# A change to a kernel

A Trainium2 kernel in Tile for eight cores. Each change is traced through the code before it is run; then its result is given, and at the end why.

## The inputs

From the reference program:

~~~python
D_MODEL = 1024
BATCH = 1
SEQ = 1024
DEPTH = 1
N_MEM = 256
ML_HEADS = 4
ML_DIM = 1024
ML_HEAD_DIM = ML_DIM // ML_HEADS
ML_CHUNK = 128
HG_EXPAND = 128
HG_DIM = 1024
HG_HEADS = HG_DIM // HG_EXPAND
HG_VDIM = HG_DIM // HG_HEADS
HG_CHUNK = 64
X_HEADS = 4
X_HEAD_DIM = D_MODEL // X_HEADS
D_FF = 2816
CONV_W = 3
EPS = 1e-6
IN_SPLITS = (2 * ML_DIM, ML_DIM, ML_DIM, 4 * ML_HEADS,
             HG_DIM, HG_DIM, HG_DIM, HG_DIM, HG_DIM,
             D_MODEL, D_MODEL)
IN_DIM = 4 * ML_DIM + 4 * ML_HEADS + 5 * HG_DIM + 2 * D_MODEL
kernel_name = "hybrid_mlstm_hgrn2_gated_merge_encoder"
_drawn_inputs = setup_float32
def setup_float32(seed: int = 0) -> dict:
    key = jax.random.key(0)
    ks = jax.random.split(key, 26)
    f32 = jnp.float32
    def nrm(k, shape, scale):
        return jax.random.normal(k, shape, f32) * scale
    def gain(k, shape):
        return 1.0 + 0.02 * jax.random.normal(k, shape, f32)
    fbias_mask = jnp.array([0.0, 1.0, 0.0, 1.0], f32)[:, None]
    ml_gate_b = (fbias_mask * jnp.linspace(3.0, 6.0, ML_HEADS, dtype=f32)[None, :])[None] \
        + nrm(ks[6], (DEPTH, 4, ML_HEADS), 0.1)
    return {
        "x": nrm(ks[0], (BATCH, SEQ, D_MODEL), 1.0),
        "mem": nrm(ks[1], (BATCH, N_MEM, D_MODEL), 1.0),
        "norm_mix_g": gain(ks[2], (DEPTH, D_MODEL)),
        "w_in": nrm(ks[3], (DEPTH, D_MODEL, IN_DIM), D_MODEL ** -0.5),
        "ml_conv_w": nrm(ks[4], (DEPTH, CONV_W, 2 * ML_DIM), CONV_W ** -0.5),
        "ml_conv_b": nrm(ks[5], (DEPTH, 2 * ML_DIM), 0.02),
        "ml_gate_b": ml_gate_b,
        "ml_norm_g": gain(ks[7], (DEPTH, ML_DIM)),
        "hg_lb": nrm(ks[8], (2, DEPTH + 1, HG_DIM), 0.1),
        "hg_norm_g": gain(ks[9], (DEPTH, HG_DIM)),
        "w_branch_m": nrm(ks[10], (DEPTH, ML_DIM, D_MODEL), ML_DIM ** -0.5),
        "w_branch_h": nrm(ks[11], (DEPTH, HG_DIM, D_MODEL), HG_DIM ** -0.5),
        "w_out": nrm(ks[12], (DEPTH, D_MODEL, D_MODEL), D_MODEL ** -0.5),
        "norm_x_g": gain(ks[13], (DEPTH, D_MODEL)),
        "norm_mem_g": gain(ks[14], (DEPTH, D_MODEL)),
        "w_q_x": nrm(ks[15], (DEPTH, D_MODEL, D_MODEL), D_MODEL ** -0.5),
        "w_kv_x": nrm(ks[16], (DEPTH, D_MODEL, 2 * D_MODEL), D_MODEL ** -0.5),
        "w_o_x": nrm(ks[17], (DEPTH, D_MODEL, D_MODEL), D_MODEL ** -0.5),
        "norm_ffn_g": gain(ks[18], (DEPTH, D_MODEL)),
        "w_up": nrm(ks[19], (DEPTH, D_MODEL, 2 * D_FF), D_MODEL ** -0.5),
        "ffn_conv_w": nrm(ks[20], (DEPTH, CONV_W, D_FF), CONV_W ** -0.5),
        "ffn_conv_b": nrm(ks[21], (DEPTH, D_FF), 0.02),
        "w_down": nrm(ks[22], (DEPTH, D_FF, D_MODEL), D_FF ** -0.5),
        "norm_final_g": gain(ks[23], (D_MODEL,)),
    }
def setup_float32(seed=0):
    import zlib
    import numpy as np
    out = dict(_drawn_inputs(seed))
    spreads = {}
    factors = {'norm_mix_g': 3.933,
     'ml_conv_b': 64.0,
     'ml_norm_g': 21.671,
     'hg_lb': 8.0,
     'hg_norm_g': 8.0,
     'norm_x_g': 8.0,
     'norm_mem_g': 8.0,
     'norm_ffn_g': 14.424,
     'ffn_conv_b': 19.316,
     'norm_final_g': 8.441}
    for name, (base, spread) in spreads.items():
        noise = np.random.default_rng([zlib.crc32(name.encode()), seed]).standard_normal(out[name].shape)
        drawn = base * np.exp(spread * noise) if base else spread * noise
        out[name] = __import__('jax').numpy.asarray(drawn.astype(out[name].dtype))
    for name, factor in factors.items():
        out[name] = (out[name] * factor).astype(out[name].dtype)
    return out
def setup_inputs():
    return {k: jnp.asarray(v).astype(jnp.bfloat16) for k, v in setup_float32(0).items()}
~~~

## The kernel

This version passes the check below. Parts that the changes do not touch are left out, as marked.

~~~python
from concourse import mybir
import concourse.bass as bass
from concourse.masks import make_identity
from concourse.replica_groups import get_cc_xor_peer_info
F = mybir.dt.float32
B = mybir.dt.bfloat16
H = mybir.dt.float16
I32 = mybir.dt.int32
A = mybir.AluOpType
AF = mybir.ActivationFunctionType
AX = mybir.AxisListType
ALL8 = ("core_a", "core_b", "hbm")
GRP = [list(range(8))]
EPS = 1e-6
NEG = -1.0e30
def input_shard_spec():
    return {
        "ml_norm_g": (None, ("core_a", "core_b")),
        "hg_norm_g": (None, ALL8),
        "hg_lb": (None, None, ALL8),
    }
class K:
    pass
def rsqrt_pool(g, out, v):
    g.nc.gpsimd.tensor_tensor(out, v, g.mhalf[:, 0 : out.shape[1]], A.pow)
def setup_consts(g):
    nc, cp = g.nc, g.cp
    g.idb = cp.tile([128, 128], B, name="idb")
    make_identity(nc, g.idb[:])
    g.idh = cp.tile([128, 128], H, name="idh")
    make_identity(nc, g.idh[:])
    g.idf = cp.tile([128, 128], F, name="idf")
    make_identity(nc, g.idf[:])
    g.mhalf = cp.tile([128, 16], F, name="mhalf")
    nc.vector.memset(g.mhalf[:], -0.5)
    g.onesf = cp.tile([128, 128], F, name="onesf")
    nc.vector.memset(g.onesf[:], 1.0)
    g.onesh = cp.tile([128, 128], H, name="onesh")
    nc.vector.memset(g.onesh[:], 1.0)
    g.onesb = cp.tile([128, 1], B, name="onesb")
    nc.vector.memset(g.onesb[:], 1.0)
    g.le = cp.tile([128, 128], F, name="le")
    g.ge = cp.tile([128, 128], F, name="ge")
    nc.gpsimd.affine_select(out=g.le[:], in_=g.onesf[:], pattern=[[1, 128]], compare_op=A.is_ge, fill=0.0, base=0, channel_multiplier=-1)
    nc.gpsimd.affine_select(out=g.ge[:], in_=g.onesf[:], pattern=[[-1, 128]], compare_op=A.is_ge, fill=0.0, base=0, channel_multiplier=1)
    g.zrow = cp.tile([128, 1], F, name="zrow")
    nc.vector.memset(g.zrow[:], 0.0)
    off = g.vpar * 64
    g.sel = cp.tile([40, 8], F, name="sel")
# ... lines 50 to 52 left out
    g.esel = cp.tile([128, 64], F, name="esel")
    nc.vector.tensor_copy(g.esel[:], g.idf[:, bass.ds(off, 64)])
    g.mown = []
    for d, m in ((0, g.le), (1, g.ge)):
        t = cp.tile([128, 64], F, name=f"mown{d}")
        nc.vector.tensor_scalar(t[:], m[:, bass.ds(off, 64)], -NEG, NEG, A.mult, A.add)
        g.mown.append(t)
def load_params(g, part):
    nc, cp, ins = g.nc, g.cp, g.ins
    v = lambda n: ins[n].rearrange("a (r c) -> (a r) c", c=128)
    if part == 0:
        rowa = cp.tile([8, 128], B, name="rowa")
# ... lines 65 to 67 left out
        t = cp.tile([128, 8], F, name="gmix")
# ... lines 69 to 71 left out
    if part == 1:
        g.rows = rows = cp.tile([78, 128], B, name="rows")
# ... lines 74 to 78 left out
        g.gb = cp.tile([128, 16], B, name="gb")
        nc.sync.dma_start(out=g.gb[:], in_=ins["ml_gate_b"].rearrange("a g h -> a (g h)").to_broadcast([128, 16]))
        g.hgn = cp.tile([128, 128], B, name="hgn")
        nc.sync.dma_start(out=g.hgn[:], in_=ins["hg_norm_g"][:, :].to_broadcast([128, 128]))
        return
    g.frow = cp.tile([104, 128], B, name="frow")
# ... lines 85 to 88 left out
def make_params(g, part):
# ... lines 90 to 94 left out
    p = cp.tile([128, n], F, name=f"prm{part}")
# ... lines 96 to 101 left out
    g.lb = cp.tile([128, 2], F, name="lb")
    dlt = cp.tile([128, 2], F, name="dlt")
# ... lines 104 to 106 left out
    g.olb = cp.tile([128, 2], F, name="olb")
    nc.vector.tensor_scalar(g.olb[:], g.lb[:], -1.0, 1.0, A.mult, A.add)
    g.nolb = cp.tile([128, 2], F, name="nolb")
    nc.vector.tensor_scalar(g.nolb[:], g.lb[:], 1.0, -1.0, A.mult, A.add)
    g.cw = cp.tile([128, 2, 4, 2], F, name="cw")
    g.mln = cp.tile([128, 2], F, name="mln")
    cw = p[:, 6:70].rearrange("p (j i r) -> p i j r", i=2, r=8)
    for r, (tile_i, half) in enumerate(((g.vpid, g.vpar), (g.vhd * 2 + (1 - g.vpar), 1 - g.vpar))):
        nc.vector.tensor_copy(g.cw[:, :, :, r : r + 1], cw[:, :, :, bass.ds(tile_i, 1)])
        nc.vector.tensor_copy(g.mln[:, r : r + 1], p[:, 4:6][:, bass.ds(half, 1)])
    g.ng["mem"] = p[:, 70:78]
def norm_stats(g, tiles, pool, jt=("t2k", 2)):
    nc = g.nc
    n = len(tiles)
    ss = pool.tile([128, n], F, tag="nss", bufs=4, name="nss")
    rs = pool.tile([128, n], F, tag="nrs", bufs=4, name="nrs")
    for i, t in enumerate(tiles):
        jk = pool.tile([128, 1024], B, tag=jt[0], bufs=jt[1], name=jt[0])
# ... lines 125 to 131 left out
def norm_scale(g, tiles, rs, pool, xt=("xh", 8)):
    nc = g.nc
    xn = []
    for i, t in enumerate(tiles):
        xh = pool.tile([128, 1024], H, tag=xt[0], bufs=xt[1], name=xt[0])
        nc.vector.tensor_scalar(xh[:], t, rs[:, i : i + 1], None, A.mult)
        xn.append(xh)
    return xn
def norm_cols(g, xn, dst, gain, ptag="ps"):
# ... lines 141 to 143 left out
    for k0 in range(0, 8, kk):
        pt = ps_tile(g, ptag)
        pb = pt[:].bitcast(H).rearrange("p (k t) -> p k t", k=kk)
        for k in range(k0, k0 + kk):
            for i, t in enumerate(xn):
                nc.tensor.transpose(pb[:, k - k0, i * 128 : (i + 1) * 128], t[:, k * 128 : (k + 1) * 128], g.idh[:])
        for k in range(k0, k0 + kk):
            if k % 2 == 0:
                nc.vector.tensor_scalar(dst(k), pb[:, k - k0], gain[:, k : k + 1], None, A.mult)
            else:
                nc.scalar.activation(dst(k), pb[:, k - k0], AF.Copy, scale=gain[:, k : k + 1])
def ps_tile(g, tag="ps"):
    return g.pp.tile([128, 512], F, tag=tag, bufs=g.psb[tag], name=tag)
def proj_T(g, w, c0, rhs_of, n, tag="ps"):
    pt = ps_tile(g, tag)
    for k in range(8):
        g.nc.tensor.matmul(pt[:, 0:n], w[:, k, c0 : c0 + 128], rhs_of(k), start=k == 0, stop=k == 7)
    return pt
def kernel(tc, ins, outs):
    nc = tc.nc
    g = K()
    g.nc, g.tc, g.ins, g.outs = nc, tc, ins, outs
    g.spid = nc.sync.partition_id()
    g.vpid = nc.vector.partition_id()
    g.apid = nc.scalar.partition_id()
    g.shd = g.spid // 2
    g.vhd = g.vpid // 2
    g.vpar = g.vpid % 2
    g.tpar = nc.tensor.partition_id() % 2
    with tc.sbuf_pool(name="cp", bufs=1) as cp, tc.sbuf_pool(name="wp", bufs=2) as wp:
        g.cp, g.wp = cp, wp
        g.kvr = cp.tile([128, 8, 512], H, name="kvr")
        g.rg = cp.tile([128, 8, 256], H, name="rg")
        g.rym = cp.tile([128, 8, 128], H, name="rym")
        g.gate = cp.tile([1, 1, 1], F, name="gate")
        g.ryh = cp.tile([128, 8, 128], H, name="ryh")
        g.W = {}
        g.w2cm = None
        g.w4cm = tc.sbuf_pool(name="w4p", bufs=4, side="right", reuse_waits="tile")
        g.w4p = g.w4cm.__enter__()
        phase1(g)
        phase2(g)
        g.w2cm.__exit__(None, None, None)
        g.e_cm.__exit__(None, None, None)
        g.w4cm.__exit__(None, None, None)
def phase1(g):
    nc, tc, ins = g.nc, g.tc, g.ins
    with tc.psum_pool(name="pp1", bufs=6) as pp, tc.sbuf_pool(name="p1", bufs=1) as p1:
        g.pp, g.p1 = pp, p1
        g.psb = {"ps": 3, "h": 2, "g": 1}
        z_cm = tc.sbuf_pool(name="zp", bufs=1, side="right")
        zp = z_cm.__enter__()
        g.zp = zp
        x_cm = tc.sbuf_pool(name="xp", bufs=1)
        xp = x_cm.__enter__()
        g.xp = xp
        xt = []
        for i in range(4):
            t = xp.tile([128, 2, 1024], B, tag="xt", bufs=4, name="xt")
            nc.sync.dma_start(out=t[:], in_=ins["x"][0, i * 256 : (i + 1) * 256, :].rearrange("(b p) c -> p b c", p=128))
            xt += [t[:, 0], t[:, 1]]
        setup_consts(g)
        load_params(g, 0)
        win = ins["w_in"][0].rearrange("(k p) c -> p k c", p=128)
        c128 = g.spid * 128
        def wload(src, tag, bufs, w, pool=zp):
            t = pool.tile([128, 8, w], B, tag=tag, bufs=bufs, name=tag)
            o = 0
            for s, n in src:
                nc.sync.dma_start(out=t[:, :, o : o + n], in_=s)
                o += n
            return t
        wff = wload([(win[:, :, bass.ds(c128 + 5136, 128)], 128)], "w2", 2, 128, xp)
        wfb = wload([(win[:, :, bass.ds(c128 + 6160, 128)], 128)], "w2", 2, 128, xp)
        wg = wload([(win[:, :, 4096:4112], 16)], "wg", 1, 16)
        whq = wload([(win[:, :, bass.ds(c128 + 4112, 128)], 128)], "w4", 4, 128, g.w4p)
        load_params(g, 1)
        wig = wload([(win[:, :, bass.ds(c128 + 7184, 128)], 128), (win[:, :, bass.ds(c128 + 8208, 128)], 128)], "w4", 4, 256, g.w4p)
        oth = (g.shd * 2 + (1 - g.spid % 2)) * 128
        wk = wload([(win[:, :, bass.ds(c128 + 1024, 128)], 128), (win[:, :, bass.ds(c128 + 2048, 128)], 128)], "w4", 4, 256, g.w4p)
        wq = wload([(win[:, :, bass.ds(c128, 128)], 128), (win[:, :, bass.ds(oth, 128)], 128)], "w4", 4, 256, g.w4p)
        wgt = wload([(win[:, :, bass.ds(c128 + 9232, 128)], 128), (win[:, :, bass.ds(c128 + 10256, 128)], 128)], "w4", 4, 256, g.w4p)
        wo = wload([(win[:, :, bass.ds(c128 + 3072, 128)], 128), (win[:, :, bass.ds(oth + 3072, 128)], 128)], "w4", 4, 256, g.w4p)
        wkvs = ins["w_kv_x"][0].rearrange("(k p) c -> p k c", p=128)
        wkv = wload([(wkvs[:, :, bass.ds(c128, 128)], 128), (wkvs[:, :, bass.ds(c128 + 1024, 128)], 128)], "w4", 4, 256, g.w4p)
        load_params(g, 2)
        for n in ("w_branch_m", "w_branch_h"):
            load_w(g, n, g.wp)
        t_cm = tc.sbuf_pool(name="tp", bufs=1, side="right")
        tp = t_cm.__enter__()
        g.tp = tp
        z = zp.tile([128, 8, 1096], H, name="z")
        nc.gpsimd.memset(z[:, :, 0:1], 0.0)
        nc.gpsimd.memset(z[:, :, 1025:1096], 0.0)
        sig = [xp.tile([128, 1024], F, tag="xt", bufs=4, name="xt") for _ in range(2)]
        for hh in range(2):
            tiles = xt[hh * 4 : hh * 4 + 4]
            norm_cols(g, norm_scale(g, tiles, norm_stats(g, tiles, xp), xp), lambda k: z[:, k, 1 + hh * 512 : 513 + hh * 512], g.ng["mix"])
            for s, w in zip(sig, (wff, wfb)):
                pt = proj_T(g, w, 0, lambda k: z[:, k, 1 + hh * 512 : 513 + hh * 512], 512)
                nc.scalar.activation(s[:, hh * 512 : hh * 512 + 512], pt[:], AF.Sigmoid)
        make_params(g, 1)
        off = g.tpar * 64
        zq = [z[:, k, bass.ds(off, 1024)].rearrange("p (s t) -> p s t", t=128) for k in range(8)]
        gp = ps_tile(g)
        for b in range(8):
            for k in range(8):
                nc.tensor.matmul(gp[:, b * 16 : b * 16 + 16], z[:, k, 1 + b * 128 : 129 + b * 128], wg[:, k, :], start=k == 0, stop=k == 7)
        g4 = p1.tile([128, 8, 4], F, name="g4")
        gpv = gp[:, 0:128].rearrange("p (b q h) -> p b q h", b=8, q=4)
        gbv = g.gb[:].rearrange("p (q h) -> p q h", q=4)
        nc.vector.tensor_tensor(g4[:], gpv[:, :, :, bass.ds(g.vhd, 1)].rearrange("p b q h -> p b (q h)"), gbv[:, :, bass.ds(g.vhd, 1)].rearrange("p q h -> p (q h)").unsqueeze(1).to_broadcast([128, 8, 4]), A.add)
        xg = g4[:].rearrange("p b (d q) -> p q d b", q=2)
        ax = p1.tile([128, 2, 8], F, name="ax")
        nc.vector.scalar_tensor_tensor(ax[:], xg[:, 1], -1.0, xg[:, 1], A.mult, A.max)
        sg = p1.tile([128, 2, 8], F, name="sg")
        nc.scalar.activation(sg[:], ax[:], AF.Sigmoid)
        lsg = p1.tile([128, 2, 8], F, name="lsg")
        nc.scalar.activation(lsg[:], sg[:], AF.Ln)
        lf = p1.tile([128, 2, 8], F, name="lf")
        nc.vector.scalar_tensor_tensor(lf[:], xg[:, 1], 0.0, lsg[:], A.min, A.add)
        Pf, kh = [], []
        for d in range(2):
            s = sig[d]
            kk = p1.tile([128, 1024], H, name=f"kh{d}")
            nc.vector.tensor_scalar(kk[:], s[:], g.nolb[:, d : d + 1], g.olb[:, d : d + 1], A.mult, A.add)
            nc.scalar.activation(s[:], s[:], AF.Ln, bias=g.lb[:, d : d + 1], scale=g.olb[:, d : d + 1])
            P = p1.tile([128, 1025], F, name=f"P{d}")
            nc.vector.memset(P[:, 0:1], 0.0)
            nc.vector.tensor_tensor_scan(P[:, 1:1025], g.onesf[:, 0:1].to_broadcast([128, 1024]), s[:], 0.0, A.mult, A.add)
            Pf.append(P)
            kh.append(kk)
        qh = p1.tile([128, 1024], H, name="qh")
        for hh in range(2):
            pt = proj_T(g, whq, 0, lambda k: z[:, k, 1 + hh * 512 : 513 + hh * 512], 512)
            th = tp.tile([128, 512], H, tag="th", bufs=3, name="th")
            nc.scalar.activation(th[:], pt[:], AF.Tanh, scale=0.5)
            nc.vector.scalar_tensor_tensor(qh[:, hh * 512 : hh * 512 + 512], th[:], 1.0, pt[:], A.add, A.mult)
        vh = p1.tile([128, 8, 128], H, name="vh")
        gg = p1.tile([128, 8, 128], H, name="gg")
        for b2 in range(4):
            pt = ps_tile(g)
            for b in (2 * b2, 2 * b2 + 1):
                for k in range(8):
                    nc.tensor.matmul(pt[:, (b % 2) * 256 : (b % 2) * 256 + 256], z[:, k, 1 + b * 128 : 129 + b * 128], wig[:, k, :], start=k == 0, stop=k == 7)
            pv = pt[:].rearrange("p (b x) -> p b x", b=2)
            nc.scalar.copy(vh[:, 2 * b2 : 2 * b2 + 2], pv[:, :, 0:128])
            th = tp.tile([128, 2, 128], H, tag="th", bufs=3, name="th")
            nc.scalar.activation(th[:], pv[:, :, 128:256], AF.Tanh, scale=0.5)
            nc.vector.scalar_tensor_tensor(gg[:, 2 * b2 : 2 * b2 + 2], th[:], 1.0, pv[:, :, 128:256], A.add, A.mult)
        ysend = p1.tile([128, 8, 128], H, name="ysend")
        yhs = p1.tile([128, 8, 128], H, name="yhs")
        ml_gates(g, g4, lf)
        x_cm.__exit__(None, None, None)
        h_cm = tc.sbuf_pool(name="hgp", bufs=2, reuse_waits="tile")
        hp = h_cm.__enter__()
        hg = hgrn(g, hp, Pf, kh, qh, vh, gg, yhs)
        mt = tp.tile([128, 2, 1024], B, tag="row", bufs=2, name="row")
        nc.sync.dma_start(out=mt[:], in_=ins["mem"][0].rearrange("(b p) c -> p b c", p=128))
        og = p1.tile([128, 2, 512], H, name="og")
        gsend = tp.tile([128, 8, 256], H, tag="row", bufs=2, name="row")
        g.wout = []
        def fill():
            yield from ml_proj(g, z, zq, wk, wq, "k")
            mem_rs = norm_stats(g, [mt[:, 0], mt[:, 1]], tp, ("t2h", 6))
            yield
            yield from ml_proj(g, z, zq, wk, wq, "q")
            nc.gpsimd.tensor_tensor(gg[:], gg[:], g.hgn[:].unsqueeze(1).to_broadcast([128, 8, 128]), A.mult)
            ml_diag(g)
            make_params(g, 2)
            for gi in range(2):
                for hh in range(2):
                    pt = proj_T(g, wgt, gi * 128, lambda k: z[:, k, 1 + hh * 512 : 513 + hh * 512], 512)
                    th = tp.tile([128, 4, 128], H, tag="th", bufs=3, name="th")
                    nc.scalar.activation(th[:], pt[:].rearrange("p (s t) -> p s t", t=128), AF.Tanh, scale=0.5)
                    nc.vector.tensor_scalar(gsend[:, hh * 4 : hh * 4 + 4, gi * 128 : gi * 128 + 128], th[:], 0.5, 0.5, A.mult, A.add)
                    yield
            load_wout(g, 0)
            load_wout(g, 1)
            alltoall(g, g.rg, gsend)
            mem_n = norm_scale(g, [mt[:, 0], mt[:, 1]], mem_rs, tp, ("t2h", 6))
            mn = tp.tile([128, 8, 256], H, tag="row", bufs=2, name="row")
            norm_cols(g, mem_n, lambda k: mn[:, k, :], g.ng["mem"])
            yield
            for ct in range(2):
                pt = proj_T(g, wo, ct * 128, lambda k: zq[k][:, :, 1:65], 512, "h")
                th = tp.tile([128, 512], H, tag="th", bufs=3, name="th")
                nc.scalar.activation(th[:], pt[:], AF.Tanh, scale=0.5)
                nc.vector.tensor_scalar(og[:, ct], th[:], 1.0, g.mln[:, ct : ct + 1], A.add, A.mult)
                yield
            kv_proj(g, mn, wkv)
            yield
        fl = fill()
        for i, _ in enumerate(hg):
            if i % 5 in (1, 4):
                next(fl, None)
        h_cm.__exit__(None, None, None)
        m_cm = tc.sbuf_pool(name="mlp", bufs=1, reuse_waits="tile")
        mp = m_cm.__enter__()
        scores = ml_scores(g, mp)
        ho = hgrn_out(g, g.o_ps, 0, gg, yhs)
        next(ho)
        next(fl)
        next(ho)
        scores(0)
        scores(1)
        load_wout(g, 2)
        alltoall(g, g.ryh, yhs)
        for j, _ in enumerate(fl):
            scores(2 + j)
        load_wout(g, 3)
        t_cm.__exit__(None, None, None)
        z_cm.__exit__(None, None, None)
        g.e_cm = tc.sbuf_pool(name="ep", bufs=1, side="right", reuse_waits="tile")
        ep = g.e_cm.__enter__()
        g.w2cm = tc.sbuf_pool(name="w2p", bufs=2, side="right", reuse_waits="tile")
        g.w2p = g.w2cm.__enter__()
        kv_gather(g)
        load_w(g, "w_q_x", g.w2p, tag="v", after=g.kvr)
        g.xo = ep.tile([128, 1024], B, name="xo")
        nc.sync.dma_start(out=g.xo[:], in_=ins["x"][0, bass.ds(g.spid * 128, 128), :])
        g.fng = ep.tile([128, 1024], B, name="fng")
        ml_attn(g, mp, scores, 3 + j, og, ysend)
        alltoall(g, g.rym, ysend)
        nc.gpsimd.tensor_copy(g.gate[:, 0, :], ysend[0:1, 7, 127:128])
        m_cm.__exit__(None, None, None)
        load_w(g, "w_o_x", g.w2p, tag="v", after=g.gate)
def alltoall(g, dst, src):
    with g.tc.collective(replica_groups=GRP, shared_outs=[dst[:]], sems=1) as cc:
        (s,) = cc.sems
        inc = cc.remote_dma_broadcast_einops(dst[:], src[:], remote_sem=s, rearrange="R p S f -> S p R f")
        cc.wait_inc(s, inc, acquire=[dst[:]])
def branch(g, w, rhs, pts, og, outs=range(4)):
    for o in outs:
        oc = og * 4 + o
        for kt in range(8):
            g.nc.tensor.matmul(pts[:, o * 128 : o * 128 + 128], g.W[w][:, kt, oc * 128 : oc * 128 + 128], rhs(kt), start=kt == 0, stop=kt == 7)
def load_w(g, name, pool, tag="w", after=None):
    t = pool.tile([128, 8, 1024], B, tag=tag, name=tag)
    if after is not None:
        g.nc.gpsimd.tensor_copy(t[0:1, 0, 0:1], after[0:1, 0, 0:1])
    g.nc.sync.dma_start(out=t[:], in_=g.ins[name][0].rearrange("(k p) c -> p k c", p=128))
    g.W[name] = t
    return t
def load_wout(g, i):
    t = g.w4p.tile([128, 8, 256], B, tag="w4", bufs=4, name="w4")
    v = t[:].rearrange("p a b -> p (a b)").rearrange("p (k c) -> p k c", k=2)
    g.nc.sync.dma_start(out=v, in_=g.ins["w_out"][0].rearrange("(k p) c -> p k c", p=128)[:, 2 * i : 2 * i + 2, :])
    g.wout.append(v)
def ml_proj(g, z, zq, wk, wq, part):
    nc, p1 = g.nc, g.p1
    def taps(shp):
        return [g.tp.tile(shp, H, tag="t2h", bufs=6, name="t2h") for _ in range(3)]
    def silu2(y, dst):
        nc.vector.tensor_tensor(y[1][:], y[1][:], y[0][:], A.add)
        nc.vector.tensor_tensor(y[1][:], y[1][:], y[2][:], A.add)
        nc.scalar.activation(y[0][:], y[1][:], AF.Tanh, scale=0.5)
        nc.vector.tensor_scalar(y[0][:], y[0][:], 1.0, None, A.add)
        nc.vector.tensor_tensor(dst, y[0][:], y[1][:], A.mult)
    if part == "k":
        g.kv2 = p1.tile([128, 2, 2048], H, name="kv2")
        y = taps([128, 1024])
        c = lambda j: g.cw[:, 1, j, 0:1]
        nc.vector.memset(y[0][:, 0:1], 0.0)
        nc.vector.memset(y[2][:, 1023:1024], 0.0)
        for hh in range(2):
            pt = proj_T(g, wk, 0, lambda k: z[:, k, 1 + hh * 512 : 513 + hh * 512], 512)
            o = hh * 512
            nc.scalar.activation(y[1][:, o : o + 512], pt[:], AF.Identity, scale=c(1), bias=c(3))
            n = 512 - hh
            nc.scalar.activation(y[0][:, o + 1 : o + 1 + n], pt[:, 0:n], AF.Copy, scale=c(0))
            f = 1 - hh
            nc.scalar.activation(y[2][:, o - 1 + f : o + 511], pt[:, f:512], AF.Copy, scale=c(2))
            yield
        silu2(y, g.kv2[:, 0, 0:1024])
        for b4 in range(2):
            pt = ps_tile(g)
            for b in range(4):
                for k in range(8):
                    t0 = 1 + (b4 * 4 + b) * 128
                    nc.tensor.matmul(pt[:, b * 128 : b * 128 + 128], z[:, k, t0 : t0 + 128], wk[:, k, 128:256], start=k == 0, stop=k == 7)
            nc.vector.tensor_copy(g.kv2[:, 0, 1024 + b4 * 512 : 1536 + b4 * 512], pt[:])
            if b4 == 0:
                yield
        with g.tc.collective(replica_groups=GRP, shared_outs=[g.kv2[:, 1]], sems=2) as cc:
            arrived, passed = cc.sems
            note = cc.remote_sem_update_broadcast(passed).ins
            for arm in g.tc.SwitchCoreId([mybir.EngineType.Pool]):
                peer = get_cc_xor_peer_info(arm.logical, 1, node_id_4=arm.node_id_4)
                cc.remote_dma_fused([
                    bass.RemoteDMATransfer(
                        dma_engine_mask=peer.peer_dma_mask,
                        srcs=[g.kv2[:, 0]],
                        dsts=[bass.Dst(g.kv2[:, 1], rid=peer.peer_routing_id, pnc=peer.peer_pid, write_sem=arrived.sem)],
                    )
                ])
            cc.wait_inc(arrived, 16, acquire=[g.kv2[:, 1]])
            cc.wait_inc(passed, note.remote_sem_inc(), acquire=[g.kv2[:, 1]])
        yield
    elif part == "q":
        g.qT = p1.tile([128, 2, 512], H, name="qT")
        for ct in range(2):
            y = taps([128, 8, 64])
            c = lambda j: g.cw[:, 0, j, ct : ct + 1]
            for hh in range(2):
                pt = proj_T(g, wq, ct * 128, lambda k: zq[k][:, hh * 4 : hh * 4 + 4, 0:66], 264)
                pv = pt[:, 0:264].rearrange("p (s t) -> p s t", t=66)
                hs = slice(hh * 4, hh * 4 + 4)
                nc.scalar.activation(y[1][:, hs, :], pv[:, :, 1:65], AF.Identity, scale=c(1), bias=c(3))
                nc.scalar.activation(y[0][:, hs, :], pv[:, :, 0:64], AF.Copy, scale=c(0))
                nc.scalar.activation(y[2][:, hs, :], pv[:, :, 2:66], AF.Copy, scale=c(2))
                if hh == 0:
                    yield
            silu2(y, g.qT[:, ct, :].rearrange("p (s t) -> p s t", t=64))
            yield
def hgrn(g, hp, Pf, kh, qh, vh, gg, yhs):
    nc = g.nc
    C80 = 80.0
    o_ps = [g.pp.tile([128, 4, 128], F, tag="o", bufs=2, name="o") for _ in range(2)]
    Kt = [hp.tile([128, 8, 4, 64], B, tag=f"Kt{d}", bufs=1, name=f"Kt{d}") for d in range(2)]
    att = [hp.tile([128, 8, 128], B, tag=f"att{d}", bufs=1, name=f"att{d}") for d in range(2)]
    dec = []
    for d in range(2):
        nc.gpsimd.memset(Kt[d][:], 0.0)
        nc.gpsimd.memset(att[d][:], 0.0)
        pv = Pf[d][:, 0:1024].rearrange("p (c t) -> p c t", t=128)[:, :, 0]
        pn = Pf[d][:, 1:1025].rearrange("p (c t) -> p c t", t=128)[:, :, 127]
        dd = hp.tile([128, 8], F, tag=f"dec{d}", bufs=1, name=f"dec{d}")
        nc.vector.tensor_tensor(dd[:], pn, pv, A.subtract)
        nc.scalar.activation(dd[:], dd[:], AF.Exp)
        dec.append(dd)
    started = [False] * 2
    S32 = [None, None]
    for step, (d, hf) in enumerate(((0, 0), (1, 1), (0, 1), (1, 0))):
        P = Pf[d]
        eng = nc.vector if step < 1 else nc.gpsimd
        t0 = hf * 512
        so = 1 - d
        seq = P[:, t0 + so : t0 + so + 512]
        q = qh[:, t0 : t0 + 512]
        kk = kh[d][:, t0 : t0 + 512]
        sgn = 1.0 if d == 0 else -1.0
        r16 = P[:, t0 : t0 + 512].rearrange("p (i t) -> p i t", t=16)[:, :, 8]
        pm = P[:, t0 : t0 + 512].rearrange("p (c t) -> p c t", t=128)
        pr = pm[:, :, 64]
        p0 = pm[:, :, 0]
        pe = P[:, t0 + 1 : t0 + 513].rearrange("p (c t) -> p c t", t=128)[:, :, 127]
        def arg(ref, nblk, blk, eng):
            a = hp.tile([128, 512], F, tag="arg", bufs=3, name="arg")
            eng.tensor_tensor(a[:].rearrange("p (c t) -> p c t", t=blk), seq.rearrange("p (c t) -> p c t", t=blk), ref.unsqueeze(2).to_broadcast([128, nblk, blk]), A.subtract)
            return a
        def ex(src, scale, shp):
            e = hp.tile(shp, B, tag="ex", bufs=3, name="ex")
            nc.scalar.activation(e[:], src, AF.Exp, scale=scale)
            return e
        a = arg(r16, 32, 16, eng)
        nc.vector.tensor_scalar(a[:], a[:], C80, -C80, A.min, A.max)
        e = ex(a[:], sgn, [128, 512])
        Qt = hp.tile([128, 512], B, tag="Qt", name="Qt")
        nc.vector.tensor_tensor(Qt[:], e[:], q, A.mult)
        yield
        ak = hp.tile([128, 8, 160], F, tag="ak", bufs=2, name="ak")
        r4 = r16.rearrange("p (c i) -> p c i", i=4)
        sq4 = seq.rearrange("p (c t) -> p c t", t=64)
        segs = []
        o = 0
        for i in range(4):
            lo, hi = (0, 16 * (i + 1)) if d == 0 else (16 * i, 64)
            n = hi - lo
            eng.tensor_tensor(ak[:, :, o : o + n], sq4[:, :, lo:hi], r4[:, :, i : i + 1].to_broadcast([128, 8, n]), A.subtract)
            segs.append((o, n, lo, hi))
            o += n
        if d == 0:
            nc.vector.tensor_scalar(ak[:], ak[:], -C80, None, A.max)
        else:
            nc.vector.tensor_scalar(ak[:], ak[:], C80, None, A.min)
        yield
        ek = hp.tile([128, 8, 160], B, tag="ek", bufs=2, name="ek")
        nc.scalar.activation(ek[:], ak[:], AF.Exp, scale=-sgn)
        k4 = kk.rearrange("p (c t) -> p c t", t=64)
        for i, (o, n, lo, hi) in enumerate(segs):
            nc.vector.tensor_tensor(Kt[d][:, :, i, lo:hi], ek[:, :, o : o + n], k4[:, :, lo:hi], A.mult)
        yield
        a = arg(pr, 4, 128, nc.gpsimd)
        av = a[:].rearrange("p (c h t) -> p c h t", h=2, t=64)
        qv = q.rearrange("p (c h t) -> p c h t", h=2, t=64)
        kv = kk.rearrange("p (c h t) -> p c h t", h=2, t=64)
        kh_, qh_ = (0, 1) if d == 0 else (1, 0)
        e = ex(av[:, :, kh_], -sgn, [128, 4, 64])
        Kx = hp.tile([128, 4, 64], B, tag="Kx", name="Kx")
        nc.vector.tensor_tensor(Kx[:], e[:], kv[:, :, kh_], A.mult)
        e = ex(av[:, :, qh_], sgn, [128, 4, 64])
        Qx = hp.tile([128, 4, 64], B, tag="Qx", name="Qx")
        nc.vector.tensor_tensor(Qx[:], e[:], qv[:, :, qh_], A.mult)
        yield
        a0 = arg(p0, 4, 128, nc.gpsimd)
        a1 = arg(pe, 4, 128, nc.gpsimd)
        eq = ex(a0[:] if d == 0 else a1[:], sgn, [128, 512])
        Qc = hp.tile([128, 512], B, tag="Qc", name="Qc")
        nc.vector.tensor_tensor(Qc[:], eq[:], q, A.mult)
        ed = ex(a1[:] if d == 0 else a0[:], -sgn, [128, 512])
        Kd = hp.tile([128, 512], B, tag="Kd", name="Kd")
        nc.vector.tensor_tensor(Kd[:], ed[:], kk, A.mult)
        yield
        pt = ps_tile(g, "h")
        for c in range(8):
            for i in range(4):
                col = (c // 2) * 128 + (c % 2) * 64 + i * 16
                nc.tensor.matmul(pt[(c % 2) * 64 : (c % 2) * 64 + 64, col : col + 16], Kt[d][:, c, i, :], Qt[:, c * 64 + i * 16 : c * 64 + i * 16 + 16], start=True, stop=True)
        for c in range(4):
            nc.tensor.matmul(pt[kh_ * 64 : kh_ * 64 + 64, c * 128 + qh_ * 64 : c * 128 + qh_ * 64 + 64], Kx[:, c, :], Qx[:, c, :], start=True, stop=True)
        pv = pt[:].rearrange("p (c h t) -> p c h t", h=2, t=64)
        ad = att[d][:, hf * 4 : hf * 4 + 4, :].rearrange("p c (h t) -> p c h t", h=2)
        msk = (g.le if d == 0 else g.ge)[:].bitcast(I32).rearrange("p (h t) -> p h t", h=2)
        for hh in range(2):
            ps_ = slice(hh * 64, hh * 64 + 64)
            nc.vector.copy_predicated(ad[ps_, :, hh], msk[ps_, hh].unsqueeze(1).to_broadcast([64, 4, 64]), pv[ps_, :, hh])
        ps_ = slice(kh_ * 64, kh_ * 64 + 64)
        (nc.scalar.copy if step < 3 else nc.vector.tensor_copy)(ad[ps_, :, qh_], pv[ps_, :, qh_])
        yield
        pt = ps_tile(g, "h")
        pb = pt[:].bitcast(B)
        for c in range(4):
            nc.tensor.transpose(pb[:, c * 128 : c * 128 + 128], Kd[:, c * 128 : c * 128 + 128], g.idb[:])
        kdn = hp.tile([128, 4, 128], B, tag="kdn", name="kdn")
# ... lines 569 to 574 left out
        for c in order:
# ... lines 576 to 582 left out
            if has_state:
                Sb = hp.tile([128, 128], B, tag=f"Sb{d}", bufs=3, name=f"Sb{d}")
                nc.scalar.copy(Sb[:], S32[d][:])
                nc.tensor.matmul(ot, Qc[:, c * 128 : c * 128 + 128], Sb[:], start=False, stop=last and c == order[3])
            Sn = hp.tile([128, 128], F, tag=f"S{d}", bufs=3, name=f"S{d}")
# ... lines 588 to 596 left out
def hgrn_out(g, o_ps, hf, gg, yhs):
    nc, tp = g.nc, g.tp
    ss = tp.tile([128, 4], F, tag="hss", bufs=2, name="hss")
    jk = tp.tile([128, 4, 128], F, tag="t2h", bufs=6, name="t2h")
# ... lines 601 to 603 left out
    rs = tp.tile([128, 4], F, tag="hrs", bufs=2, name="hrs")
    rsqrt_pool(g, rs[:], ss[:])
    yield
    y = tp.tile([128, 4, 128], H, tag="th", bufs=3, name="th")
# ... lines 608 to 614 left out
def ml_gates(g, g4, lf):
    nc = g.nc
    mp = g.p1
    off = g.vpar * 64
    g.acol, g.mbc, g.ad, Bns = [], [], [], []
    g.emo = mp.tile([128, 8], F, name="emo")
    ac = mp.tile([128, 40], F, name="ac")
    nc.vector.memset(ac[:], 0.0)
    rev = lambda d, t: t if d == 0 else t[:, ::-1]
    for d in range(2):
# ... lines 625 to 628 left out
        tot = mp.tile([128, 8], F, name=f"tot{d}")
        nc.vector.tensor_copy(tot[:], pt[:, 8:16])
        inc = mp.tile([128, 8], F, name=f"inc{d}")
        nc.vector.tensor_tensor_scan(rev(d, inc[:]), g.onesf[:, 0:8], rev(d, tot[:]), 0.0, A.mult, A.add)
        nc.vector.tensor_tensor(inc[:], inc[:], tot[:], A.subtract)
        Bn = mp.tile([128, 8], F, name=f"Bn{d}")
# ... lines 635 to 641 left out
    R = mp.tile([40, 128], F, name="R")
    bm = mp.tile([40, 1], F, name="bm")
    cr = mp.tile([1, 40], F, name="cr")
# ... lines 645 to 656 left out
    cc = mp.tile([40, 1], F, name="cc")
    nc.vector.tensor_copy(cc[:], pr[0:40, 64:65])
    Ro = mp.tile([40, 64], F, name="Ro")
    nc.vector.tensor_scalar(Ro[:], R[:, bass.ds(off, 64)], cc[:], None, A.max)
    X = g.tp.tile([40, 8, 64], F, tag="row", bufs=2, name="row")
    nc.vector.tensor_tensor(X[:], Ro[:].unsqueeze(1).to_broadcast([40, 8, 64]), g.sel[:].unsqueeze(2).to_broadcast([40, 8, 64]), A.mult)
    for d in range(2):
# ... lines 664 to 666 left out
        mb = mp.tile([128, 512], F, name=f"mbc{d}")
# ... lines 668 to 675 left out
        em = mp.tile([128, 4], F, name=f"em{d}")
# ... lines 677 to 680 left out
def ml_diag(g):
    nc = g.nc
    for d in range(2):
        ad = g.p1.tile([128, 8, 64], F, name=f"ad{d}")
        bc = lambda a, ax: a.unsqueeze(ax).to_broadcast([128, 8, 64])
        nc.gpsimd.tensor_tensor(ad[:], bc(g.acol[d], 2), g.mbc[d][:].rearrange("p (j t) -> p j t", t=64), A.subtract)
        nc.gpsimd.tensor_tensor(ad[:], ad[:], bc(g.mown[d][:], 1), A.add)
        g.ad.append(ad)
def kv_proj(g, mn, wkv):
    nc, tc = g.nc, g.tc
    g.kvs = kvs = g.p1.tile([128, 512], H, name="kvs")
    pt = proj_T(g, wkv, 0, lambda k: mn[:, k, :], 256)
    for m in range(2):
        for k in range(8):
            nc.tensor.matmul(pt[:, 256 + m * 128 : 384 + m * 128], mn[:, k, m * 128 : m * 128 + 128], wkv[:, k, 128:256], start=k == 0, stop=k == 7)
    nc.scalar.copy(kvs[:], pt[:])
def kv_gather(g):
    tc, kvs = g.tc, g.kvs
    with tc.collective(replica_groups=GRP, shared_outs=[g.kvr[:]], sems=1) as cc:
        (s,) = cc.sems
        inc = cc.remote_dma_broadcast_einops(g.kvr[:], kvs[:], remote_sem=s, repeat="R p f -> S p R f")
        cc.wait_inc(s, inc, acquire=[g.kvr[:]])
def ml_scores(g, mp):
    nc = g.nc
    SC = 1.0 / 64
    g.Ps = []
    for d in range(2):
        D = mp.tile([128, 4608], B, name=f"D{d}")
# ... lines 709 to 714 left out
    def fill(j):
        if j < 7:
            nc.scalar.activation(g.Ps[0][:, j, (j + 1) * 64 : 512], g.mbc[0][:, (j + 1) * 64 : 512], AF.Exp, bias=g.acol[0][:, j : j + 1], scale=-1.0)
        if j > 0:
            nc.scalar.activation(g.Ps[1][:, j, 0 : j * 64], g.mbc[1][:, 0 : j * 64], AF.Exp, bias=g.acol[1][:, j : j + 1], scale=-1.0)
        sp = ps_tile(g)
        for ct in range(2):
            nc.tensor.matmul(sp[:], g.kv2[:, ct, j * 128 : j * 128 + 128], g.qT[:, ct, :], start=ct == 0, stop=ct == 1)
        nc.vector.scalar_tensor_tensor(g.Ps[0][:, j, j * 64 : 512], sp[:, j * 64 : 512], SC, g.Ps[0][:, j, j * 64 : 512], A.mult, A.mult)
        nc.vector.scalar_tensor_tensor(g.Ps[1][:, j, 0 : (j + 1) * 64], sp[:, 0 : (j + 1) * 64], SC, g.Ps[1][:, j, 0 : (j + 1) * 64], A.mult, A.mult)
    return fill
def ml_attn(g, mp, scores, j0, og, ysend):
    nc = g.nc
    Ps = g.Ps
    ym = mp.tile([128, 4, 256], H, name="ym")
    num = [[None] * 4, [None] * 4]
    for d, tag in ((0, "o"), (1, "h")):
        for pair in range(2):
            pt = g.pp.tile([128, 512], F, tag=tag, bufs=2, name=tag)
# ... lines 734 to 736 left out
    h1 = mp.tile([128, 4, 256], F, name="h1")
    def pv(j, d, ts):
        for t in ts:
            lhs = Ps[d][:, j, t * 128 : t * 128 + 128]
            if d == 0:
                first, last = j == 0 and t % 2 == 0, j == 2 * t + 1 and t % 2 == 1
            else:
                first, last = j == 4 * (t // 2) and t % 2 == 0, j == 7 and t % 2 == 1
            nc.tensor.matmul(num[d][t], lhs, g.kv2[:, :, 1024 + j * 128 : 1152 + j * 128], start=first, stop=last)
            c = 2 * (t % 2) + d
            nc.tensor.matmul(den[t // 2][:, c : c + 1], lhs, g.onesb[:], start=j == 0 and d == 0 and t % 2 == 0, stop=j == 7 and d == 1 and t % 2 == 1)
    for j in range(8):
        if j0 + j < 8:
            scores(j0 + j)
        pv(j, 0, range(j // 2, 4))
        pv(j, 1, range(0 if j < 4 else 2, j // 2 + 1))
# ... lines 753 to 756 left out
    mh = mp.tile([128, 2], F, name="mh")
    nc.gpsimd.tensor_copy(mh[:], g.kvr[:, 0, 0:2])
    nc.gpsimd.memset(mh[:], -0.5)
    for t0 in (2, 0):
        rr = mp.tile([128, 4], F, tag="rr", bufs=2, name="rr")
# ... lines 762 to 765 left out
        ss = mp.tile([128, 2], F, tag="mss", bufs=2, name="mss")
        for i in range(2):
            t = t0 + i
            h0 = mp.tile([128, 256], F, tag="h0", bufs=4, name="h0")
# ... lines 770 to 773 left out
        rs = mp.tile([128, 2], F, tag="mrs", bufs=2, name="mrs")
# ... lines 775 to 786 left out
        for ct in range(2):
            dst = ysend[:, 2 * t0 : 2 * t0 + 4, :][:, :, bass.ds((g.vpar if ct == 0 else 1 - g.vpar) * 64, 64)]
            cs = lambda v: v.rearrange("p (s t) -> p s t", t=64)
            nc.vector.tensor_tensor(dst, cs(pb[:, ct * 256 : ct * 256 + 256]), cs(og[:, ct, t0 * 128 : t0 * 128 + 256]), A.mult)
    pl = ps_tile(g, "g")
    branch(g, "w_branch_h", lambda kt: g.ryh[:, kt, :], pl, 1, (2, 3))
    one = mp.tile([128, 1], F, name="one")
    nc.vector.tensor_copy(one[:], ysend[:, 3, 127:128])
    nc.vector.memset(one[:], 1.0)
    for pt, a, b, o in ((ph[0], 0, 4, 0), (ph[1], 0, 2, 4), (pl, 2, 4, 4)):
        v = g.rg[:, o + a : o + b, 128:256]
        nc.vector.scalar_tensor_tensor(v, pt[:, a * 128 : b * 128].rearrange("p (o t) -> p o t", t=128), one[:], v, A.mult, A.mult)
def rs_of(g, x, pool, cuts=(0, 512, 1024)):
    nc = g.nc
    n = len(cuts) - 1
    ss = pool.tile([128, n], F, tag="rss", bufs=2, name="rss")
    v = pool.tile([128, n], F, tag="rv", bufs=2, name="rv")
    for h in range(n):
        jk = pool.tile([128, 512], B, tag="rjk", bufs=2, name="rjk")
        nc.scalar.activation(jk[:, 0 : cuts[h + 1] - cuts[h]], x[:, cuts[h] : cuts[h + 1]], AF.Square, accum_out=ss[:, h : h + 1])
        nc.vector.tensor_scalar(v[:, h : h + 1], ss[:, h : h + 1], v[:, h - 1 : h] if h else 1024 * EPS, 1.0 / 1024 if h == n - 1 else None, A.add, *([A.mult] if h == n - 1 else []))
    rs = pool.tile([128, 1], F, tag="rrs", bufs=2, name="rrs")
    rsqrt_pool(g, rs[:], v[:, n - 1 : n])
    return rs
def x_T(g, x, ident, gain, dst):
    nc = g.nc
    for h in range(2):
        pt = ps_tile(g)
        for k in range(4):
            nc.tensor.matmul(pt[:, k * 128 : k * 128 + 128], x[:, (h * 4 + k) * 128 : (h * 4 + k + 1) * 128], ident[:], start=True, stop=True)
        nc.vector.tensor_tensor(dst(h), pt[:].rearrange("p (k t) -> p k t", t=128), gain[:, h * 4 : h * 4 + 4].unsqueeze(2).to_broadcast([128, 4, 128]), A.mult)
def phase2(g):
    nc, tc, ins = g.nc, g.tc, g.ins
    w2p = g.w2p
    with tc.psum_pool(name="pp2", bufs=6, reuse_waits="tile") as pp, tc.sbuf_pool(name="w3p", bufs=3, reuse_waits="tile") as w3p, tc.sbuf_pool(name="p2", bufs=1, reuse_waits="tile") as p2:
        g.pp = pp
        g.psb = {"ps": 6}
        W = g.W
# ... lines 825 to 829 left out
        def load_up(i, after):
            t = slots[i][0].tile([128, 8, 1024], B, tag=slots[i][1], name=slots[i][1])
            nc.gpsimd.tensor_copy(t[0:1, 0, 0:1], after)
            nc.sync.dma_start(out=t[:, :, 0 : cols[i][1]], in_=up[:, :, cols[i][0] : cols[i][0] + cols[i][1]])
            UP.append(t)
# ... lines 835 to 837 left out
        mg = p2.tile([128, 8, 128], H, name="mg")
        for og in range(2):
            pm = ps_tile(g)
            branch(g, "w_branch_m", lambda kt: g.rym[:, 2 * (kt // 2) : 2 * (kt // 2) + 2, (kt % 2) * 64 : (kt % 2) * 64 + 64], pm, og)
            t0 = p2.tile([128, 4, 128], F, tag="mt", bufs=2, name="mt")
            nc.vector.tensor_tensor(t0[:], pm[:].rearrange("p (o t) -> p o t", t=128), g.rg[:, og * 4 : og * 4 + 4, 0:128], A.mult)
            nc.vector.tensor_tensor(mg[:, og * 4 : og * 4 + 4, :], t0[:], g.rg[:, og * 4 : og * 4 + 4, 128:256], A.add)
        def dense_res(lhsT_of, nk, w_of, res, dst):
            for h in range(2):
                pt = ps_tile(g)
                for k in range(nk):
                    nc.tensor.matmul(pt[:], lhsT_of(k), w_of(k)[:, h * 512 : h * 512 + 512], start=k == 0, stop=k == nk - 1)
                nc.vector.tensor_tensor(dst[:, h * 512 : h * 512 + 512], pt[:], res[:, h * 512 : h * 512 + 512], A.add)
        x1 = p2.tile([128, 1024], H, name="x1")
        dense_res(lambda k: mg[:, k, :], 8, lambda k: g.wout[k // 2][:, k % 2], g.xo, x1)
        uT = p2.tile([128, 8, 128], H, name="uT")
# ... lines 854 to 856 left out
        qx = p2.tile([128, 8, 128], H, name="qx")
        mx = p2.tile([128, 4], F, name="mx")
        sm = p2.tile([128, 4], F, name="sm")
        pr = p2.tile([128, 4, 256], B, name="pr")
        pT = p2.tile([128, 8, 128], B, name="pT")
        aT = p2.tile([128, 8, 128], B, name="aT")
        x2 = p2.tile([128, 1024], H, name="x2")
        def cols4(pt, w_of, act, n=4, halves=(0, 1)):
            for kh in halves:
                for o in range(n):
                    for k in range(kh * 4, kh * 4 + 4):
                        nc.tensor.matmul(pt[:, o * 128 : o * 128 + 128], w_of(o, k), act(k), start=o == 0 and k == 0, stop=o == n - 1 and k == 7)
        def query(og, kh):
            cols4(pq[og], lambda o, k: W["w_q_x"][:, k, (og * 4 + o) * 128 : (og * 4 + o) * 128 + 128], lambda k: uT[:, k, :], halves=(kh,))
            if kh:
                (nc.vector.tensor_copy if og else nc.scalar.copy)(qx[:, og * 4 : og * 4 + 4, :], pq[og][:].rearrange("p (o t) -> p o t", t=128))
        def probs(hp_):
            sp = ps_tile(g)
# ... lines 875 to 886 left out
        def probs_T(hp_):
            pt = ps_tile(g)
            pb = pt[:].bitcast(B)
            for i in range(4):
                hx, m = 2 * hp_ + i // 2, i % 2
                nc.tensor.transpose(pb[:, i * 128 : i * 128 + 128], pr[:, hx, m * 128 : m * 128 + 128], g.idb[:])
            (nc.vector.tensor_copy if hp_ else nc.scalar.copy)(pT[:, hp_ * 4 : hp_ * 4 + 4, :], pb[:, 0:512].rearrange("p (k t) -> p k t", t=128))
        def attend(hp_):
            pt = ps_tile(g)
            for o in range(4):
                ct = hp_ * 4 + o
                hx = ct // 2
                for m in range(2):
                    nc.tensor.matmul(pt[:, o * 128 : o * 128 + 128], g.kvr[:, ct, 256 + m * 128 : 384 + m * 128], pT[:, hx * 2 + m, :], start=m == 0, stop=m == 1)
            (nc.scalar.copy if hp_ else nc.vector.tensor_copy)(aT[:, hp_ * 4 : hp_ * 4 + 4, :], pt[:].rearrange("p (o t) -> p o t", t=128))
        def project(kh, h):
            for k in range(kh * 4, kh * 4 + 4):
                nc.tensor.matmul(pw[h][:], aT[:, k, :], W["w_o_x"][:, k, h * 512 : h * 512 + 512], start=k == 0, stop=k == 7)
        pq = [ps_tile(g) for _ in range(2)]
        for og, kh in ((0, 0), (0, 1), (1, 0)):
            query(og, kh)
        probs(0)
        query(1, 1)
# ... lines 910 to 912 left out
        pw = [g.pp.tile([128, 512], F, tag="o", bufs=2, name="o") for _ in range(2)]
# ... lines 914 to 920 left out
        xr = p2.tile([128, 8, 128], H, name="xr")
        x_T(g, x2, g.idh, g.ng["ffn"], lambda h: xr[:, h * 4 : h * 4 + 4, :])
        rs = rs_of(g, x2, p2)
        dg = p2.tile([128, 128], H, name="dg")
        nc.vector.tensor_scalar(dg[:], g.idh[:], rs[:], None, A.mult)
        bT = p2.tile([128, 22, 128], B, name="bT")
        def up_b(b4):
            pt = ps_tile(g)
            n = min(4, 22 - b4 * 4)
            tile_of = lambda o: UP[(b4 * 4 + o) // 8][:, :, ((b4 * 4 + o) % 8) * 128 : ((b4 * 4 + o) % 8) * 128 + 128]
            cols4(pt, lambda o, k: tile_of(o)[:, k, :], lambda k: xr[:, k, :], n)
            return pt, n
# ... lines 933 to 935 left out
        rsb = p2.tile([128, 128], H, name="rsb")
        nc.vector.tensor_copy(rsb[:], prs[:, 0:128])
        vT = p2.tile([128, 8, 130], H, name="vT")
        nc.vector.tensor_tensor(vT[:, :, 1:129], xr[:], rsb[:].unsqueeze(1).to_broadcast([128, 8, 128]), A.mult)
        es = p2.tile([128, 8, 2], H, name="es")
        nc.vector.tensor_copy(es[:, :, 0:1], vT[:, :, 1:2])
        nc.vector.tensor_copy(es[:, :, 1:2], vT[:, :, 128:129])
        er = p2.tile([128, 10, 16], H, name="er")
# ... lines 944 to 952 left out
        for b4 in range(6):
            pt, n = first_b if b4 == 0 else up_b(b4)
            nc.vector.tensor_tensor(bT[:, b4 * 4 : b4 * 4 + n, :], pt[:, 0 : n * 128].rearrange("p (o t) -> p o t", t=128), rsb[:].unsqueeze(1).to_broadcast([128, n, 128]), A.mult)
            if b4 == 2:
                for c in range(3):
                    t = g.w4p.tile([128, 8, 256], B, tag="w4", bufs=4, name="w4")
# ... lines 959 to 961 left out
                for k0, n, pl, tg in ((0, 8, w2p, "v"), (8, 8, w2p, "v"), (16, 6, w3p, "u")):
                    t = pl.tile([128, 8, 1024], B, tag=tg, name=tg)
# ... lines 964 to 968 left out
        hT = p2.tile([128, 22, 128], B, name="hT")
        for a3 in range(8):
            pt = ps_tile(g)
            n = min(3, 22 - a3 * 3)
            cv = p2.tile([128, 3, 128], F, tag="cv", bufs=3, name="cv")
            ge = p2.tile([128, 3, 128], B, tag="ge", bufs=3, name="ge")
# ... lines 975 to 987 left out
        x3 = p2.tile([128, 1024], F, name="x3")
        pts = [g.pp.tile([128, 512], F, tag="o", bufs=2, name="o") for _ in range(2)]
        for k, h in [(k, h) for k in range(16) for h in range(2)] + [(k, h) for h in range(2) for k in range(16, 22)]:
                nc.tensor.matmul(pts[h][:], hT[:, k, :], DN[k // 8][:, k % 8, h * 512 : h * 512 + 512], start=k == 0, stop=k == 21)
        yo = p2.tile([128, 1024], B, name="yo")
        ot = w3p.tile([128, 2, 8, 512], B, tag="u", name="u")
# ... lines 994 to 997 left out
        xg = p2.tile([128, 512], F, name="xg")
# ... lines 999 to 1009 left out
~~~

## The check

Each version is built for the chip and then run in the instruction-level simulator with its race detector on. The run must end, and the outputs must be finite and agree with the reference within bounds. A version can fail by a data race, a semaphore race, a deadlock, NaN or inf, wrong values, a read of memory that it has not written, or a refusal by the build. The simulator fills memory that was never written with NaN and refuses most reads of bytes that still belong to an earlier tile. Tile gives a tile its slot at its first write; tiles of one tag take their slots in the order in which the code first writes them, while other ready work may be reordered; a deadlock over slots is found when the kernel is built.

## Change 1, to the kernel above

~~~diff
--- before.py
+++ after.py
@@ -345,12 +345,12 @@
         next(ho)
         next(fl)
         next(ho)
-        scores(0)
-        scores(1)
+        for j in range(3):
+            scores(j)
         load_wout(g, 2)
         alltoall(g, g.ryh, yhs)
-        for j, _ in enumerate(fl):
-            scores(2 + j)
+        for _ in fl:
+            pass
         load_wout(g, 3)
         t_cm.__exit__(None, None, None)
         z_cm.__exit__(None, None, None)
@@ -363,7 +363,7 @@
         g.xo = ep.tile([128, 1024], B, name="xo")
         nc.sync.dma_start(out=g.xo[:], in_=ins["x"][0, bass.ds(g.spid * 128, 128), :])
         g.fng = ep.tile([128, 1024], B, name="fng")
-        ml_attn(g, mp, scores, 3 + j, og, ysend)
+        ml_attn(g, mp, scores, 3, og, ysend)
         alltoall(g, g.rym, ysend)
         nc.gpsimd.tensor_copy(g.gate[:, 0, :], ysend[0:1, 7, 127:128])
         m_cm.__exit__(None, None, None)
~~~

### Trace

1. Hunk 1a: `scores(0)`, `scores(1)` become `for j in range(3): scores(j)`, so `scores(2)` is traced before `load_wout(g, 2)` and `alltoall(g, g.ryh, yhs)`. It touches Ps, kv2, qT and one "ps" bank per call. Hunk 1b: the drain of `fl` no longer calls `scores(2 + j)`. Hunk 2: `ml_attn` receives 3 instead of `3 + j`.

2. What was the old j0? Yields of `fill`: `ml_proj` "k" gives 2 + 1 + 1 = 4, then one after `mem_rs` (5), "q" gives 4 (9), gates 4 (13), memory norm (14), `wo` 2 (16), `kv_proj` 1 (17). Part of hgrn is left out, so the number of trips through its loop is not printed. The passing version needs `load_wout` 0 and 1 (the 14th resume) before `load_wout(g, 2)`, since `g.wout.append(v)` fixes the order. It also needs at least one yield left so that j exists. So 14 to 16 resumes are used, 1 to 3 remain, and old j0 was 3 to 5. With three left the old drain did scores 2, 3, 4 and passed 5.

3. Are all scores still made exactly once? The prefix makes 0, 1, 2. In ml_attn, `if j0 + j < 8: scores(j0 + j)` gives j=0: 3; j=1: 4; j=4: 7; j=5: 8, skipped. The full set 0 to 7 appears once each.

4. Is each score made before its use? `pv(j, 0, ...)` and `pv(j, 1, ...)` read `Ps[d][:, j, ...]`. At j=0 column 0 is from the prefix; at j=3 column 3 was traced in trip 0; at j=7 column 7 was traced in trip 4. Every writer is traced before its readers, in the prefix or three trips earlier, so Tile records a read after a write.

5. Does `scores(2)` read data not yet written at its new place? It reads `g.kv2[:, ct, 256:384]`, `g.qT[:, ct, :]`, `g.mbc`, `g.acol` and Ps. kv2 half 0 is written by `silu2`; half 1 arrives under `cc.wait_inc(arrived, 16, acquire=[g.kv2[:, 1]])`, traced by resume 4. qT is complete by resume 9. mbc and acol come from `ml_gates`, called before hgrn. Ps is made by `ml_scores`, partly left out, before `scores(0)`. Index 2 has the shape of its neighbours: `(j + 1) * 64 : 512` is 192:512. This closes.

6. Does dropping the scores from the drain leave `fl` short of anything? The remaining trips do at most the `wo` projections into "h", th and og, then `kv_proj` in "ps". None reads Ps. `for _ in fl: pass` still runs to the end, so `g.kvs` exists before `kv_gather`. The collectives are traced in the same order; no increment or wait moves.

7. Do "ps" slots still turn over? The tag has 3 banks; "h" 2, "g" 1 and "o" 2 fill the eight. Each score takes one bank, written by two matmuls with `start=ct == 0`, and read by two `scalar_tensor_tensor` on VectorE, after which it is released. Those readers need only Ps and sp. Each has one PSUM input (sp); the other is SBUF, which the Trainium skill's PSUM page allows. ScalarE writes only SBUF here. No bank is shared with num, which sits in "o" and "h".

8. Could the later scores in ml_attn meet banks held by others? Scores now run through trip j=4, where the old code ended at j=2 to j=4. The placement of den and ph is in left-out lines of ml_attn, so whether ph takes "ps" banks inside the loop cannot be seen. In the printed part, `pl = ps_tile(g, "g")` and the ph reads come after the loop. With den in "ps" one bank would still rotate, because a score's release does not depend on pv.

9. Do the accumulations change? `first` and `last` in pv depend on j, d and t only, and the order of pv calls is unchanged. A score matmul between them has its own bank, so its start flag clears only that bank, as the PSUM page states for `first_mm`.

10. Are pool lifetimes safe? The scores made past `t_cm.__exit__` and `z_cm.__exit__` use mp and p1 tiles (Ps, kv2, qT, mbc, acol), and p1 and mp are still open. Nothing they read lies in tp or zp. The variable j left by the prefix loop is not used later.

11. Weighing: the riskiest access is `pv(3, ...)` reading the column written by `scores(3)` within ml_attn; `if j0 + j < 8: scores(j0 + j)` with j0 = 3 closes it. What remains is a possible bank shortage in unseen lines of ml_attn. A pass is forecast.

Verdict before the run: it passes the check (chance of passing: 85 in 100).

### Result

The version passed the check.

## Why change 1 passed

A near version read memory that it had not written, or went out of bounds:

~~~text
concourse.bass_interp.WorkerFailure: Worker process crashed during simulation: 1 (exit code 1), 4 (exit code 1), 8 (exit code 1)
Worker 1 raised RuntimeError: Attempt to read data for sbuf tensor D0_2009 (id: 254) accessed memory that's potentially conflicting with
- Kt0_706 (line 463, id: 118)
(The other workers' errors are in this exception's `raised`, and on stderr.)
~~~

From that version to this one:

~~~diff
--- before.py
+++ after.py
@@ -364,5 +364,5 @@
         nc.sync.dma_start(out=g.xo[:], in_=ins["x"][0, bass.ds(g.spid * 128, 128), :])
         g.fng = ep.tile([128, 1024], B, name="fng")
-        ml_attn(g, mp, scores, 3 + j, og, ysend)
+        ml_attn(g, mp, scores, 3, og, ysend)
         alltoall(g, g.rym, ysend)
         nc.gpsimd.tensor_copy(g.gate[:, 0, :], ysend[0:1, 7, 127:128])
~~~

The rule comes from the code: the indices done before `ml_attn` and those from its `j0` upward must together be 0 to 7. The place most easily broken is the start index. The drain of `fl` makes no scores any more, so only `for j in range(3): scores(j)` runs beforehand, giving 0, 1 and 2. With `j0` = 3, `if j0 + j < 8: scores(j0 + j)` makes 3 to 7 in trips 0 to 4. `pv` in trip j reads column j of `Ps`, so columns 3 to 7 are each made three trips ahead.

The near version passed `3 + j`. After the prefix loop j is 2, so `j0` was 5: trips 0 to 2 made 5, 6 and 7, and nobody made 3 or 4. Trip 3 then reads `Ps[0][:, 3]` in three slices from 128 to 512, and in the printed code only `scores(3)` writes 256:512 of it. The tile D0 comes from the pool "mlp", opened after "hgp" was closed, and its bytes had belonged to `Kt0`. That is the pair in the message, D0 against Kt0. The message does not name the column; column 3 in `pv(3, 0, ...)` is the likely first read. How `Ps` is laid over D0 is left out. The literal 3 removes exactly that gap.

On a chip. No chip run of this version is shown, and a pass in the simulator leaves that open.

The trace in hindsight. The forecast was right. Step 3 decided it: the prefix makes 0 to 2 and trips 0 to 4 make 3 to 7. Step 4 matched each column to its `pv`, and step 11 named `pv(3, ...)`, reading the column written by `scores(3)`, as the riskiest access, which is where the near version most likely failed. Recounted: 17 yields, 14 to 16 resumes, 1 to 3 left, an old start index of 3 to 5, and 3 + 2 + 1 + 2 banks. Step 2 left the hgrn trip count open, and step 8 left open where den and ph sit; both rest on left-out lines. The result settles step 8's bank doubt for this version: it was built and ran to its end.

To carry over. When work is moved out of a loop whose counter later serves as a start index, recompute that index from the loop that now owns the name, and list every index made before and after the hand-over against the columns that are read.
